# A change to a kernel

A Trainium2 kernel in raw Bass. Each change is traced through the code before it is run; then its result is given, and at the end why.

## The inputs

From the reference program:

~~~python
D_MODEL = 2048
BATCH = 1
SEQ = 256
DEPTH = 1
CTX_LEN = 256
GRID_W = 64
GLA_HEADS = 4
GLA_V_WIDTH = D_MODEL // 2
GLA_K_WIDTH = GLA_V_WIDTH // 2
GLA_HEAD_K = GLA_K_WIDTH // GLA_HEADS
GLA_HEAD_V = GLA_V_WIDTH // GLA_HEADS
GLA_GATE_RANK = 16
GLA_GATE_TEMP = 16.0
GLA_CHUNK = 64
HY_WIDTH = D_MODEL // 2
HY_EMB_DIM = 33
HY_FILTER_HIDDEN = 64
HY_N_INNER = 2
HY_FAST_DECAY = 0.3
HY_SLOW_DECAY = 1.5
HY_DECAY_TARGET = 1e-2
FFN_HIDDEN = ((8 * D_MODEL // 3 + 255) // 256) * 256
NORM_EPS = 1e-6
IN_SIZES = (GLA_K_WIDTH, GLA_K_WIDTH, GLA_V_WIDTH, GLA_GATE_RANK, GLA_GATE_RANK,
            GLA_V_WIDTH, 3 * HY_WIDTH, 2 * D_MODEL)
IN_WIDTH = sum(IN_SIZES)
IN_OFFSETS = tuple(sum(IN_SIZES[:i + 1]) for i in range(len(IN_SIZES) - 1))
CTX_COL_START = IN_SIZES[0]
CTX_COL_END = sum(IN_SIZES[:5])
kernel_name = "hybrid_gla_hyena_dit_layer"
~~~

The reference program's inputs, by name, type and shape:

~~~text
x: float32 [1, 256, 2048]
c: float32 [1, 2048]
ctx: float32 [1, 256, 2048]
c_ctx: float32 [2048]
w_ada: float32 [1, 2048, 12288]
b_ada: float32 [1, 12288]
norm_pre_mix: float32 [1, 2048]
norm_post_mix: float32 [1, 2048]
norm_pre_ffn: float32 [1, 2048]
norm_post_ffn: float32 [1, 2048]
w_in: float32 [1, 2048, 10272]
gla_wg_f: float32 [1, 16, 512]
gla_bg_f: float32 [1, 512]
gla_wg_b: float32 [1, 16, 512]
gla_bg_b: float32 [1, 512]
gla_norm: float32 [1, 256]
hy_short_w: float32 [1, 3, 3072]
hy_short_b: float32 [1, 3072]
hy_emb_w: float32 [1, 33, 64]
hy_emb_b: float32 [1, 64]
hy_mlp_w: float32 [1, 2, 64, 64]
hy_mlp_b: float32 [1, 2, 64]
hy_freq: float32 [1, 3, 64]
hy_out_w: float32 [1, 64, 2048]
hy_skip: float32 [1, 1024]
p_gla: float32 [1, 1024, 2048]
p_hy: float32 [1, 1024, 2048]
w_out: float32 [1, 2048, 2048]
ffn_gate: float32 [1, 2048, 5632]
ffn_up: float32 [1, 2048, 5632]
ffn_down: float32 [1, 5632, 2048]
~~~

## The kernel

This version passes the check below. Parts that the changes do not touch are left out, as marked.

~~~python
import math
from contextlib import ExitStack
import numpy as np
import concourse.bass as bass
from concourse import mybir
D, SEQ, CTX = 2048, 256, 256
HEADS, DK, DV, RANK = 4, 128, 256, 16
KW_, VW_ = HEADS * DK, HEADS * DV
CHUNK, TEMP = 64, 16.0
HY, EMB, HID = 1024, 33, 64
FFN = 5632
EPS = 1e-6
P = 128
KD = D // P
C_Q, C_K, C_V, C_LR = 0, KW_, 2 * KW_, 2 * KW_ + VW_
C_G = C_LR + 2 * RANK
C_ZH = C_G + VW_
C_MG = C_ZH + 3 * HY
K_ID, K_ONE, K_TRI, K_TRC, K_REL, K_FWD = 0, 128, 256, 640, 896, 1408
K_SEL = K_FWD + 1024
K_END = K_SEL + 32
def layer(nc, x, c, ctxt, c_ctx, w_ada, b_ada, n_pre_mix, n_post_mix, n_pre_ffn, n_post_ffn, w_in,
# ... lines 23 to 27 left out
    MUL, ADD, SUB = ALU.mult, ALU.add, ALU.subtract
    es = ExitStack()
    with es:
        def sem(name):
            return es.enter_context(nc.semaphore(name))
        KB = 1024
        O_RAW, O_HI, O_A2, O_ACC, O_GB = 0, 32 * KB, 48 * KB, 56 * KB, 64 * KB
        O_HX, O_RC, O_M, O_C = 72 * KB, 104 * KB, 136 * KB, 192 * KB
        O_COL = O_C + K_END * 4
# ... lines 37 to 40 left out
        es.enter_context(nc.sbuf_tensor("arena", [P, ARENA], u8))
        BASE = nc.sbuf_base - ARENA
        def at(name, off, shape, dt=f32):
            return nc.alloc_sbuf_tensor_at(name, shape, dt, offset=BASE + off)
# ... lines 45 to 51 left out
        hxc = at("hxc", O_HX, [P, 2, KD, 512], f32r)
        hx, hc = hxc[:, 0], hxc[:, 1]
        ada_raw = [at(f"ada_raw{i}", O_M + o * KB, [P, 4, 512]) for i, o in enumerate((0, 8, 48))]
        kvp = at("kvp", O_A2, [P, 12, 512])
        win = at("win", O_HX + 8 * KB, [P, 2, HY])
# ... lines 57 to 60 left out
        kk = at("kk", O_RC + 16 * KB, [P, 2, 2, HY])
        toks = at("toks", O_M + 16 * KB, [P, 4, D])
        outw = at("outw", O_RC + 24 * KB, [HID, D])
        modrow = at("modrow", O_EVC, [P, 512])
        lrq = at("lrq", O_EVC, [P, 512])
        lrw = at("lrw", O_C + K_TRI * 4, [P, KD, 32])
        hdn = at("hdn", O_C + K_TRI * 4 + 2048, [HID, 2, 256])
# ... lines 68 to 73 stand in the diff
        mlpw = at("mlpw", O_RAW + 5 * KB + 256, [HID, 2, HID])
        vrow1 = at("vrow1", O_RAW + 8 * KB, [P, P])
# ... lines 76 to 91 left out
        ssq = at("ssq", O_RC + 28 * KB, [P, HEADS, SEQ])
# ... lines 93 to 113 left out
        pa = at("pa", O_M + 38 * KB, [P, 2, SEQ])
# ... lines 115 to 126 left out
        cp = at("cp", O_C, [P, K_END])
        col1 = at("col1", O_COL, [P, P])
        col2 = at("col2", O_COL + 512, [P, 112])
        modc = at("modc", O_COL + 960, [P, 6, KD])
# ... lines 131 to 133 left out
        st = at("st", O_COL + 1472, [P, 40])
        eps = at("eps", O_COL + 1632, [P, 1])
# ... lines 136 to 145 left out
        ps = es.enter_context(nc.psum_tensor("ps", [P, 4096], f32))
        def bank(b, n=1):
            return ps[:, 512 * b:512 * (b + n)]
        def halves(b, part):
            return bank(b, 2).rearrange("p (t h n) -> p t h n", t=2, h=2)[:, :, part, :]
        kk_dram = nc.dram_tensor("kk_dram", [P, 4 * HY], f32, kind="Internal").ap()
# ... lines 152 to 158 stand in the diff
        ada_in = [sem(f"ada_in{i}") for i in range(3)]
        ada_mm, ada_rows = sem("ada_mm"), sem("ada_rows")
        ada_cols, ada_mod = sem("ada_cols"), sem("ada_mod")
# ... lines 162 to 169 stand in the diff
        hi_done, lo_done, mm_done = sem("hi_done"), sem("lo_done"), sem("mm_done")
        ev_act, ev_dve, gate_done = sem("ev_act"), sem("ev_dve"), sem("gate_done")
        x_sem = {e: sem(f"step_{e}") for e in "pda"}
        a2_in = [sem(f"a2_in{i}") for i in range(2)]
        a2_done = sem("a2_done")
        s_wgz, s_kks, s_kkl, s_inv = sem("s_wgz"), sem("s_kks"), sem("s_kkl"), sem("s_inv")
        s_row = [sem(f"s_row{i}") for i in range(4)]
        s_x1 = sem("s_x1")
        j_act, j_dve, j_pe = sem("j_act"), sem("j_dve"), sem("j_pe")
        j_cols, j_mod, j_x, w_half = sem("j_cols"), sem("j_mod"), sem("j_x"), sem("w_half")
# ... lines 180 to 188 left out
        c_act, c_dve, c_pe = sem("c_act"), sem("c_dve"), sem("c_pe")
        NKV = 24
        GROUPS = ([("q", i, 4) for i in range(2)] + [("g", i, 4) for i in range(4)]
# ... lines 192 to 194 left out
        UNITS = [(None, "kv", u % 3, u // 3, False) for u in range(NKV)]
# ... lines 196 to 201 left out
        N_GRP = {kind: [n for n, gr in enumerate(GROUPS) if gr[0] == kind] for kind, _, _ in GROUPS}
        def last_unit(n):
# ... lines 204 to 210 stand in the diff
            return 3 + u % 5 if u < NKV else u % RING
        def arrival(u):
# ... lines 213 to 215 left out
        def banks_of(n):
            kind, i, _ = GROUPS[n]
# ... lines 218 to 234 stand in the diff
        def steps_at(u):
            return [n for n, s in enumerate(STEPS) if s[2] == u]
        def upto(table, engine, n):
            return sum(engine in s[-1] for s in table[:n + 1])
        def enter_step(eng, me, table, sems, n):
            order = table[n][-1]
            k = order.index(me)
            for e in (order[:k] if k else "pda"):
                v = upto(table, e, n if k else n - 1)
# ... lines 244 to 254 stand in the diff
        START += [("sine", i, "pda") for i in range(3)]
# ... lines 256 to 269 stand in the diff
            w3 = w_in.rearrange("(k p) n -> p k n", p=P)
            if kind == "kv":
                return w3[:, 2 * q:2 * q + 2, C_K + 512 * i:C_K + 512 * (i + 1)], 2
            if kind in ("q", "g", "zh", "mg"):
                c0 = {"q": C_Q, "g": C_G, "zh": C_ZH, "mg": C_MG}[kind] + 256 * i
# ... lines 275 to 280 left out
        def _(sp):
            for v, r0, nr in ((c, 0, 16), (c_ctx, 16, 16)):
                sp.dma_start(vrow1[r0:r0 + nr, :], v.rearrange("a (r n) -> (a r) n", n=P)
# ... lines 284 to 296 stand in the diff
                    sp.wait_ge(ada_mm, n - 2)
                for c_ in range(2):
# ... lines 299 to 301 left out
            def weight_load(uu):
                if NKV <= uu < NKV + 3:
                    sp.wait_ge(a2_done, 32)
                    sp.wait_ge(ada_cols, NB)
                elif NKV + 3 <= uu < NKV + RING:
                    unit_done(sp, max(u for u in range(NKV) if slot_of(u) == uu - NKV))
                elif uu >= NKV + RING:
                    unit_done(sp, uu - RING)
                elif uu >= 5:
                    unit_done(sp, uu - 5)
                srcw, kt_n = unit_source(uu)
                dst = raw[:, slot_of(uu), :].rearrange("p (k n) -> p k n", k=kt_n)
                sp.dma_start(dst, srcw).then_inc(arrival(uu)[0], 16)
            for n in range(3):
                ada_load(n)
# ... lines 317 to 331 stand in the diff
                weight_load(uu)
            gate3 = w_gate.rearrange("(k p) n -> p k n", p=P)
            up3 = w_up.rearrange("(k p) n -> p k n", p=P)
            with sp.Fori(0, NG // 2) as it:
                for j in range(16):
                    w3 = (gate3, up3)[j // 4 % 2]
                    sp.wait_ge(mm_done, it * 16 + (NM + j - RING + 1))
# ... lines 339 to 342 left out
            with sp.Fori(0, FFN // P // 4) as it:
                for j in range(8):
                    sp.wait_ge(mm_done, it * 8 + (NM + NF + j - RING + 1))
# ... lines 346 to 349 left out
            for t in range(2):
                for hh in range(2):
                    sp.wait_ge(e_dve, 1 + 2 * t + hh)
                    sp.dma_start(out[P * t:P * (t + 1), 1024 * hh:1024 * (hh + 1)],
                                 yo[:, t, 1024 * hh:1024 * (hh + 1)]).then_inc(s_out, 16)
# ... lines 355 to 363 stand in the diff
                    pool.wait_ge(a2_done, a - 1)
                r = a % 32
                if a < 32:
                    c0, k, dst = 3 * D + 1024 * (a // 16), a % 16, a2k[:, a % 2, :]
                else:
# ... lines 369 to 379 stand in the diff
            pool.wait_ge(s_zero, 4)
# ... lines 381 to 398 stand in the diff
                a2_load(a)
# ... lines 400 to 404 left out
            pool.dma_start(grow[:], b_ada[:, 5 * D:6 * D].broadcast_to([P, D])).then_inc(s_row[2], 16)
# ... lines 406 to 410 left out
        def _(act):
            mine = [0]
            def link(ins):
                mine[0] += 1
                ins.then_inc(c_act, 1)
                act.wait_ge(c_act, mine[0])
# ... lines 417 to 426 left out
            def start_step(name, i=0):
                enter_step(act, "a", START, t_sem, startno(name, i))
                done = t_sem["a"]
                if name == "turn":
                    act.wait_ge(s_zero, 3)
                    nc.scalar.activation(cs, col1[:, 0:2 * KD].rearrange("p (a k) -> p a k", a=2),
                                         ACT.Silu).then_inc(done, 1)
# ... lines 434 to 442 stand in the diff
                    unit_done(act, uu - 4)
                nc.scalar.activation(hi[:, uu % 4, :], raw[:, slot_of(uu), :], ACT.Copy
                                     ).then_inc(hi_done, 1)
            def rows(b):
                act.wait_ge(ada_mm, 4 * b + 4)
# ... lines 448 to 490 stand in the diff
                    spectrum(4)
                if b < NB - 1:
                    rows(b + 1)
                    if b == 2:
# ... lines 495 to 501 stand in the diff
                    spectrum(7)
# ... lines 503 to 525 left out
            def step(n):
# ... lines 527 to 545 left out
                elif name == "cum":
# ... lines 547 to 549 left out
                    nc.scalar.activation(em[:].rearrange("p a b n -> p (a b) n"), r, ACT.Exp,
                                         scale=-1.0).then_inc(done, 1)
                elif name == "mix":
                    nc.scalar.activation(ot[:, 2 * i:2 * i + 2, :],
                                         bank(0).rearrange("p (e n) -> p e n", e=2), ACT.Copy)
                    nc.scalar.activation(o2[:], bank(0).rearrange("p (e n) -> p e n", e=2),
# ... lines 556 to 563 stand in the diff
            for uu in range(NKV + 3, NM):
                cut_high(uu)
# ... lines 566 to 675 left out
        def _(dve):
            mine = [0]
            V = nc.vector
            def link(ins):
                mine[0] += 1
                ins.then_inc(c_dve, 1)
                dve.wait_ge(c_dve, mine[0])
# ... lines 683 to 685 left out
            def start_step(name, i=0):
                enter_step(dve, "d", START, t_sem, startno(name, i))
                done = t_sem["d"]
                if name == "turn":
                    if i == 0:
# ... lines 691 to 697 left out
                        link(ins)
                    else:
# ... lines 700 to 706 stand in the diff
                                         MUL, ADD))
                    link(V.tensor_scalar(hdt[:, 1, :], hdt[:, 1, :], -big, None, ADD))
# ... lines 709 to 716 left out
            def filter_part(m):
                i, cols = m // 4, slice(512 * (m // 2 % 2), 512 * (m // 2 % 2 + 1))
                if m == 0:
                    dve.wait_ge(s_win, 32)
                dve.wait_ge(flt_pe, m + 1)
                ins = V.tensor_tensor((filt_f, filt_b)[m % 2][:, cols], bank(7), win[:, i, cols], MUL)
                if m % 2 == 0:
                    ins.then_inc(flt_dve, 1)
                    return
                link(ins)
                if m == 1 or m == 3:
                    link(V.memset(filt_b[0:1, cols], 0.0))
                V.tensor_tensor(filt_e[:, i, cols], filt_f[:, cols], filt_b[:, cols], ADD)
                V.tensor_tensor(filt_o[:, i, cols], filt_f[:, cols], filt_b[:, cols], SUB
                                ).then_inc(flt_dve, 1)
            def a2(a):
                r = a % 32
                dve.wait_ge(a2_in[a % 2], 16 * (a // 2 + 1))
                if a < 32:
                    k, src, dst = a % 16, a2k[:, a % 2, :], acck[:]
                    if a == 16:
                        dve.wait_ge(ada_cols, 5)
                else:
# ... lines 740 to 746 stand in the diff
                        dve.wait_ge(j_cols, 1)
                if k == 0:
                    V.tensor_scalar(dst, src, cs[:, 0, 0:1], None, MUL).then_inc(a2_done, 1)
                else:
# ... lines 751 to 761 stand in the diff
                kt_ = slice(2 * b, 2 * b + 2)
                if b in (4, 7):
                    k0 = 8 * (b // 7)
                    V.tensor_tensor(modc[:, 5, k0:k0 + 8], bank(6)[:, 16:24],
                                    col1[:, B_SH2 + k0:B_SH2 + k0 + 8], ADD)
                V.tensor_tensor(modc[:, 2:4, kt_], m[:, 0], modb[:, 0, :, kt_], ADD)
# ... lines 768 to 793 stand in the diff
                        (vl, vc)[s_][:, t, 512 * (g_ - 1):512 * g_]
                V.tensor_tensor(dst, bank(idx % 4), part, ADD).then_inc(kv_ev, 1)
            def cut_low(uu):
                V.tensor_tensor(lo[:, slot_of(uu), :], raw[:, slot_of(uu), :],
                                hi[:, uu % 4, :].bitcast(f32), SUB).then_inc(lo_done, 1)
            def unit_low(uu):
                dve.wait_ge(hi_done, uu + 1)
# ... lines 801 to 836 stand in the diff
                dve.wait_ge(ev_act, n + 1)
# ... lines 838 to 841 left out
                elif kind in ("g", "mg"):
                    if kind == "g":
                        dve.wait_ge(x_sem["p"], upto(STEPS, "p", stepno("ctxs")))
                    dst = (g if kind == "g" else mg)[:, 2 * i:2 * i + 2]
                    V.tensor_tensor(dst, halves(b, 0), evc[:], ADD).then_inc(ev_dve, 1)
                elif kind == "zh":
                    link(V.tensor_tensor(evc[:], halves(b, 0), evc[:], ADD))
                    part, tile0 = i // 4, 2 * (i % 4)
                    dst = (x0[:, tile0:tile0 + 2], u_[:, tile0:tile0 + 2], zc[:])[part]
# ... lines 851 to 1107 left out
            def finish_tile(t):
# ... lines 1109 to 1116 left out
                for half in range(2):
                    cols = slice(1024 * half, 1024 * (half + 1))
# ... lines 1119 to 1132 left out
        def _(pe):
            mm, turn = nc.tensor.matmul, nc.tensor.transpose
            def start_step(name, i=0):
# ... lines 1136 to 1142 stand in the diff
                    pe.wait_ge(s_vec, 16 * 7)
                    turn(bank(5)[:, 0:112], vrow2[:], ident[0:112, 0:112]).then_inc(done, 1)
# ... lines 1145 to 1151 stand in the diff
                    pe.wait_ge(t_sem["a"], upto(START, "a", startno("sine", 2)))
                else:
                    pe.wait_ge(flt_dve, m)
                i, c0 = m // 4, HY * (m % 2) + 512 * (m // 2 % 2)
                mm(bank(7), hdn[:, 0, P * i:P * (i + 1)], outw[:, c0:c0 + 512], start=True, stop=True
                   ).then_inc(flt_pe, 1)
            def spectrum(m):
                if m == 0:
                    pe.wait_ge(s_fwd, 16)
                    pe.wait_ge(flt_dve, 8)
# ... lines 1162 to 1164 left out
                src = (filt_e, filt_o)[k]
# ... lines 1166 to 1169 left out
            def ada_unit(n):
                pe.wait_ge(ada_in[n % 3], 32 * (n // 3 + 1))
                if n >= 4 and n % 4 == 0:
                    pe.wait_ge(ada_mod, n // 4)
                for q in range(4):
                    ins = mm(bank(6)[32 * q:32 * q + 32, :], csp[:, 4 * (n % 4) + q, :],
                             ada_raw[n % 3][:, q, :], start=(n % 4 == 0), stop=(n % 4 == 3),
                             tile_position=(0, 32 * q))
                ins.then_inc(ada_mm, 1)
            def columns(b):
                pe.wait_ge(ada_rows, b + 1)
                for r in range(4):
                    ins = mm(bank(6)[:, 2 * r:2 * r + 2], modrow[:, P * r:P * (r + 1)], sel[:, 0:2],
                             start=True, stop=True)
                if b in (4, 7):
                    pe.wait_ge(a2_done, 16 * (1 + b // 7))
                    for j in range(8):
# ... lines 1187 to 1197 stand in the diff
            def rank_products(m):
# ... lines 1199 to 1205 stand in the diff
                             lrw[:, k, :], toks[:, :, P * k:P * (k + 1)], start=(m == 0),
                             stop=(m == 3), tile_position=(0, 32 * q))
# ... lines 1208 to 1212 left out
            def token_products(b, feat, t, k, uu, c0, first, last):
                h_, l_ = feat[:, k, P * t:P * (t + 1)], feat[:, k, 256 + P * t:256 + P * (t + 1)]
                w_h, w_l = hi[:, uu % 4, c0:c0 + 512], lo[:, slot_of(uu), c0:c0 + 512]
                mm(bank(b), h_, w_h, start=first, stop=False)
# ... lines 1217 to 1233 stand in the diff
                n, kind, i, q, _ = UNITS[uu]
                b = banks_of(n)
                if q == 0:
# ... lines 1237 to 1239 left out
                    if kind == "p" and i == 0:
                        for e in "pda":
                            if e != "p":
                                pe.wait_ge(x_sem[e], upto(STEPS, e, stepno("red")))
# ... lines 1244 to 1250 left out
                elif kind == "p":
                    feat, bb = (ohl, b) if q < 2 else (yhl, b + 2)
# ... lines 1253 to 1265 left out
            def step(n):
                name, i, _, order = STEPS[n]
# ... lines 1268 to 1274 stand in the diff
                    for q in range(4):
                        ins = mm(bank(q), ones, acc[:, 512 * q:512 * (q + 1)], start=True, stop=True)
# ... lines 1277 to 1283 left out
                elif name == "ctxw":
                    pe.wait_ge(s_tri, 16)
                    for d in range(2):
                        for t in range(2):
                            far = 1 - t if (t == 0) == (d == 0) else None
                            cols = slice(512 * d, 512 * (d + 1))
# ... lines 1290 to 1385 left out
            def head_squares():
                for e in range(2):
                    ins = mm(bank(3)[:, 0:SEQ], ones, o2[:, e, :], start=(e == 0), stop=(e == 1))
                return ins
# ... lines 1390 to 1405 stand in the diff
                    if b == NB - 1:
                        ins.then_inc(mm_done, NKV)
                for idx in range(12):
                    kv_piece(b, idx)
# ... lines 1410 to 1415 stand in the diff
                        else:
# ... lines 1417 to 1559 left out
    win = np.exp(-tt * deltas[None, :]).astype(f)
# ... lines 1561 to 1592 left out
~~~

## The check

Each version is built for the chip and then run in the instruction-level simulator with its race detector on. The run must end, and the outputs must be finite and agree with the reference within bounds. A version can fail by a data race, a semaphore race, a deadlock, NaN or inf, wrong values, a read of memory that it has not written, or a refusal by the build. The simulator fills memory that was never written with NaN and refuses most reads of bytes that still belong to an earlier tile.

## Change 1, to the kernel above

~~~diff
--- before.py
+++ after.py
@@ -68,6 +68,7 @@
         a2k = at("a2k", O_RAW, [P, 2, 1024])
         acck = at("acck", O_RAW + 8 * KB, [P, 1024])
         junk = at("junk", O_GB, [P, D])
+        junkc = at("junkc", O_HX + 16 * KB, [P, D])
         hdt = at("hdt", O_RAW, [HID, 4, 256])
         ztile = at("ztile", O_RAW + 4 * KB, [EMB, 256])
         embw = at("embw", O_RAW + 5 * KB, [EMB, HID])
@@ -152,7 +153,7 @@
         s_emb, s_fwd = sem("s_emb"), sem("s_fwd")
         s_vec = sem("s_vec")
         s_zero = sem("s_zero")
-        s_x, s_ctx = sem("s_x"), sem("s_ctx")
+        s_x, s_ctx = sem("s_x"), [sem(f"s_ctx{i}") for i in range(2)]
         s_rms, s_norm = sem("s_rms"), sem("s_norm")
         s_lrw, s_tri = sem("s_lrw"), sem("s_tri")
         s_win = sem("s_win")
@@ -162,8 +163,8 @@
         turned, evt_done, hx_done = sem("turned"), sem("evt_done"), sem("hx_done")
         flt_pe, flt_dve = sem("flt_pe"), sem("flt_dve")
         spec_pe, spec_act = sem("spec_pe"), sem("spec_act")
-        kv_pe, kv_ev = sem("kv_pe"), sem("kv_ev")
-        s_id, s_vec1 = sem("s_id"), sem("s_vec1")
+        kv_pe, kv_ev, kv_ev0 = sem("kv_pe"), sem("kv_ev"), sem("kv_ev0")
+        s_id, s_vec0, s_vec1 = sem("s_id"), sem("s_vec0"), sem("s_vec1")
         t_sem = {e: sem(f"start_{e}") for e in "pda"}
         kvw_in = [sem(f"kvw_in{i}") for i in range(5)]
         w_in_s = [sem(f"w_in{i}") for i in range(RING)]
@@ -204,7 +205,7 @@
             return NKV + sum(cnt for _, _, cnt in GROUPS[:n + 1]) - 1
         def unit_done(eng, u):
             if u < NKV:
-                eng.wait_ge(kv_pe, 4 * (u + 1))
+                eng.wait_ge(kv_pe, 4 * (u + 1) if u >= 3 else 8 + 2 * u)
             else:
                 eng.wait_ge(mm_done, u + 1)
         def slot_of(u):
@@ -218,17 +219,18 @@
             if kind in ("p", "w"):
                 return 4 * (i % 2)
             return 4 + 2 * (n % 2)
-        STEPS = [("lrsum", 0, 25, "apd"), ("decay", 1, 30, "pad"), ("ctxw", 0, 32, "pad"),
-                 ("ctxs", 0, 34, "pa"), ("decay", 0, 37, "pad"), ("kstate", 0, 39, "pad"),
-                 ("kturn", 0, 41, "pad")]
+        STEPS = [("lrsum", 0, 25, "apd"), ("decay", 1, 27, "pad"), ("ctxw", 0, 32, "pad"),
+                 ("ctxs", 0, 35, "pa"), ("decay", 0, 37, "pad"), ("kstate", 0, 42, "pad"),
+                 ("kturn", 0, 44, "pad")]
         for h in range(HEADS):
-            STEPS += [("cum", h, 43 + 8 * h, "pad"), ("score", h, 46 + 8 * h, "pd"),
-                      ("mix", h, 49 + 8 * h, "pa")]
-        STEPS += [("sumsq", 0, 76, "pda"), ("onorm", 0, 78, "d"), ("onorm", 1, 80, "d"),
-                  ("onorm", 2, 82, "d"), ("onorm", 3, 84, "d"), ("uturn", 0, 87, "pa")]
-        STEPS += [("dft", i, 93 + 5 * i, "pd") for i in range(4)]
-        STEPS += [("idft", 0, 114, "pd"), ("idft", 1, 118, "pd"), ("red", 0, 121, "pd"),
-                  ("cut", 0, 124, "d"), ("row", 0, 127, "d"), ("cut", 1, 133, "d")]
+            STEPS += [("cum", h, 46 + 8 * h, "pad"), ("score", h, 49 + 8 * h, "pd"),
+                      ("mix", h, 52 + 8 * h, "pa")]
+        STEPS += [("sumsq", 0, 79, "pda"), ("onorm", 0, 81, "d"), ("gsilu", 0, 82, "a"),
+                  ("onorm", 1, 83, "d"), ("gsilu", 1, 84, "a"), ("onorm", 2, 85, "d"),
+                  ("onorm", 3, 87, "d"), ("uturn", 0, 90, "pa")]
+        STEPS += [("dft", i, 96 + 5 * i, "pd") for i in range(4)]
+        STEPS += [("idft", 0, 117, "pd"), ("idft", 1, 121, "pd"), ("red", 0, 124, "pd"),
+                  ("cut", 0, 127, "d"), ("row", 0, 130, "d"), ("cut", 1, 136, "d")]
         PLACE = {(0, 0): 0, (0, 2): 1, (1, 1): 2, (1, 2): 3, (0, 1): 4, (1, 0): 5}
         def stepno(name, i=0):
             return next(n for n, s in enumerate(STEPS) if s[:2] == (name, i))
@@ -244,11 +246,11 @@
                 if v and (k or e != me):
                     eng.wait_ge(sems[e], v)
         A2_CHUNK = [3, 2, 4, 5]
-        A2_KV = [(5, 7), (3, 7, 11), (0, 2, 4, 6, 9, 11), (0, 2, 3, 4, 6, 11), (0, 2, 3, 4, 6, 11),
-                 (0, 2, 3, 4, 6, 11), (0, 2, 3), ()]
-        A2_AT = ([28 + int(2.4 * a) for a in range(24)] + [96 + 2 * a for a in range(8)]
-                 + [131 + 2 * a for a in range(14)] + [160 + 6 * a for a in range(5)]
-                 + [193 + 2 * a for a in range(13)])
+        A2_KV = [(), (8, 10, 11), (0, 2, 3, 4, 6, 10, 11), (0, 2, 3, 4, 5, 6, 10, 11),
+                 (0, 2, 3, 4, 6, 11), (0, 2, 3, 6, 11), (0, 2, 5), ()]
+        A2_AT = ([28 + int(2.4 * a) for a in range(19)] + [99 + 2 * a for a in range(13)]
+                 + [134 + 2 * a for a in range(13)] + [160 + 6 * a for a in range(5)]
+                 + [198 + int(1.6 * a) for a in range(14)])
         def a2_at(u):
             return [32 + a for a, v in enumerate(A2_AT) if v == u]
         START = [("turn", 0, "pda"), ("turn", 1, "pd")]
@@ -256,14 +258,25 @@
         def startno(name, i=0):
             return next(n for n, s in enumerate(START) if s[:2] == (name, i))
         NB = 8
-        AFTER = [{1: "a", 3: "at", 5: "a", 8: "a", 9: "c"}, {0: "a", 1: "at", 3: "a", 6: "a", 8: "c"}]
-        AFTER += [{0: "a", 1: "at", 2: "a", 5: "a", 7: "c"} for _ in range(NB - 3)] + [{}]
-        MOD_AT = [9, 8] + [7] * (NB - 3)
-        FILT_AFTER = [{1: 0, 4: 1, 7: 2, 10: 3}, {0: 4, 2: 5, 4: 6, 6: 7}] + [{}] * (NB - 2)
-        SPEC_AFTER = {0: 0, 1: 1, 2: 2, 3: 3, 4: 4, 6: 5, 8: 6, 10: 7}
+        AFTER = [{1: "a", 4: "x", 5: "a", 7: "at", 8: "a", 9: "c"},
+                 {0: "a", 1: "at", 3: "a", 5: "a", 7: "c", 10: "a"}]
+        AFTER += [{0: "a", 1: "t", 3: "a", 5: "a", 7: "c", 10: "a"} for _ in range(NB - 4)]
+        AFTER += [{0: "a", 1: "t", 3: "a", 5: "a", 7: "c"}, {}]
+        MOD_AT = 7
+        FILT_AFTER = [{6: 0, 8: 1, 10: 2, 11: 3}, {0: 4, 2: 5, 4: 6, 6: 7}] + [{}] * (NB - 2)
+        SPEC_AFTER = {0: 0, 1: 1, 2: 2, 3: 3, 4: 4, 6: 5, 8: 6, 9: 7}
         LR_BEFORE = {3: 0, 4: 1, 5: 2, 7: 3}
         def nth_unit(b, idx):
-            return 4 * (b + 1) + sum(AFTER[b].get(i, "").count("a") for i in range(idx))
+            return 4 * (b + 1) + (b > 1) + sum(AFTER[b].get(i, "").count("a") for i in range(idx))
+        def piece(b, idx):
+            if b:
+                return idx // 4, idx // 2 % 2, idx % 2
+            return idx // 2 % 3, idx // 6, idx % 2
+        def parts_out(eng, n):
+            if n <= 12:
+                eng.wait_ge(kv_ev0, n)
+            else:
+                eng.wait_ge(kv_ev, n - 12)
         block = es.enter_context(nc.Block())
         def unit_source(u):
             n, kind, i, q, last = UNITS[u]
@@ -284,13 +297,7 @@
                              ).then_inc(s_vec1, 16)
             for c0, c1 in ((K_ID, K_ONE + P), (K_SEL, K_END)):
                 sp.dma_start(cp[:, c0:c1], k_pack[:, c0:c1]).then_inc(s_id, 16)
-            for v, r0, nr in ((b_ada[:, 0:2 * D], 32, 32), (b_ada[:, 3 * D:5 * D], 64, 32),
-                              (n_pre_mix, 96, 16), (n_pre_ffn, 112, 16)):
-                sp.dma_start(vrow1[r0:r0 + nr, :], v.rearrange("a (r n) -> (a r) n", n=P)
-                             ).then_inc(s_vec1, 16)
-            for t0, t, landed in ((0, x, s_x), (2, ctxt, s_ctx)):
-                sp.dma_start(toks[:, t0:t0 + 2, :], t.rearrange("(t p) n -> p t n", p=P)
-                             ).then_inc(landed, 16)
+            sp.dma_start(toks[:, 0:2, :], x.rearrange("(t p) n -> p t n", p=P)).then_inc(s_x, 16)
             ada = w_ada[:, 0:2 * D].rearrange("(k p) (c n) -> p k c n", p=P, c=2)
             def ada_load(n):
                 if n >= 3:
@@ -317,15 +324,22 @@
             weight_load(0)
             ada_load(3)
             weight_load(1)
+            for t in range(2):
+                sp.dma_start(toks[:, 2 + t, :], ctxt[P * t:P * (t + 1), :]).then_inc(s_ctx[t], 16)
             weight_load(2)
             for b in range(NB - 1):
                 for n in range(3):
                     ada_load(4 * b + 4 + n)
-                for g_ in range(2):
-                    weight_load(3 * b + 3 + g_)
+                    if b == 0 and n == 1:
+                        sp.dma_start(outw[:], out_w).then_inc(s_win, 16)
+                weight_load(3 * b + 3)
+                if b == 0:
+                    sp.dma_start(win[:], k_win.rearrange("(t p) n -> p t n", p=P)
+                                 ).then_inc(s_win, 16)
                 ada_load(4 * b + 7)
+                weight_load(3 * b + 4)
                 weight_load(3 * b + 5)
-                if b == 0:
+                if b == 1:
                     sp.dma_start(lrw[:], w_in.rearrange("(k p) n -> p k n", p=P)
                                  [:, :, C_LR:C_LR + 2 * RANK]).then_inc(s_lrw, 16)
             for uu in range(NKV, NM):
@@ -355,9 +369,10 @@
             sp.wait_ge(s_out, 64)
         @block.gpsimd
         def _(pool):
-            pool.dma_start(outw[:], out_w).then_inc(s_win, 16)
-            pool.dma_start(win[:], k_win.rearrange("(t p) n -> p t n", p=P)).then_inc(s_win, 16)
-            pool.dma_start(cp[:, K_FWD:K_SEL], k_pack[:, K_FWD:K_SEL]).then_inc(s_fwd, 16)
+            for v, r0, nr in ((b_ada[:, 0:2 * D], 32, 32), (b_ada[:, 3 * D:5 * D], 64, 32),
+                              (n_pre_mix, 96, 16), (n_pre_ffn, 112, 16)):
+                pool.dma_start(vrow1[r0:r0 + nr, :], v.rearrange("a (r n) -> (a r) n", n=P)
+                               ).then_inc(s_vec0, 16)
             ada = w_ada.rearrange("(k p) n -> p k n", p=P)
             def a2_load(a):
                 if a >= 2:
@@ -369,11 +384,18 @@
                     c0, k, dst = D * A2_CHUNK[a // 32] + 1024 * (r % 2), r // 2, a2raw[:, a % 2, :]
                 pool.dma_start(dst, ada[:, k, c0:c0 + 1024]).then_inc(a2_in[a % 2], 16)
             pool.wait_ge(t_sem["a"], upto(START, "a", startno("sine", 2)))
-            for a in range(13):
+            pool.wait_ge(kv_pe, 12)
+            pool.dma_start(cp[:, K_FWD:K_SEL], k_pack[:, K_FWD:K_SEL]).then_inc(s_fwd, 16)
+            kk_half = kk[:].rearrange("p a b n -> p a (b n)")
+            for a in range(6):
+                a2_load(a)
+            pool.wait_ge(spec_act, 4)
+            pool.dma_start(kk_dram[:, 0:2 * HY], kk_half[:, 0]).then_inc(s_kks, 16)
+            for a in range(6, 9):
                 a2_load(a)
             pool.wait_ge(spec_act, 8)
-            pool.dma_start(kk_dram, kk[:].rearrange("p a b n -> p (a b n)")).then_inc(s_kks, 16)
-            for a in range(13, 32):
+            pool.dma_start(kk_dram[:, 2 * HY:4 * HY], kk_half[:, 1]).then_inc(s_kks, 16)
+            for a in range(9, 32):
                 a2_load(a)
             pool.wait_ge(kv_pe, 12 * (NB - 1) + 1)
             pool.dma_start(cp[:, K_TRI:K_FWD], k_pack[:, K_TRI:K_FWD]).then_inc(s_tri, 16)
@@ -381,18 +403,20 @@
             for dst, srcw in ((wgz[0:RANK, 0:KW_], wg_f), (wgz[RANK:2 * RANK, KW_:2 * KW_], wg_b),
                               (wgz[32:33, 0:KW_], bg_f), (wgz[32:33, KW_:2 * KW_], bg_b)):
                 pool.dma_start(dst, srcw).then_inc(s_wgz, 16)
-            pool.wait_ge(kv_ev, 12 * NB)
-            for a in range(32, 56):
+            pool.wait_ge(kv_ev, 12 * (NB - 1))
+            for a in range(32, 51):
                 a2_load(a)
             for e in "pda":
                 pool.wait_ge(x_sem[e], upto(STEPS, e, stepno("onorm", 3)))
-            pool.wait_ge(s_kks, 16)
+            pool.wait_ge(s_kks, 32)
             pool.dma_start(kk2[:].rearrange("p a b n -> p (a b n)"), kk_dram).then_inc(s_kkl, 16)
             pool.dma_start(inv[:], k_inv.rearrange("k p n -> p k n")).then_inc(s_inv, 16)
-            for a in range(56, 64):
+            for a in range(51, 59):
                 a2_load(a)
             pool.wait_ge(x_sem["d"], upto(STEPS, "d", stepno("dft", 3)))
             pool.dma_start(grow[:], b_ada[:, 2 * D:3 * D].broadcast_to([P, D])).then_inc(s_row[0], 16)
+            for a in range(59, 64):
+                a2_load(a)
             pool.wait_ge(x_sem["p"], upto(STEPS, "p", stepno("red")))
             pool.dma_start(acc[:], n_post_mix.broadcast_to([P, D])).then_inc(s_row[1], 16)
             for a in range(64, 84):
@@ -434,9 +458,22 @@
                 else:
                     nc.scalar.activation(hdn[:, i % 2, :], hdt[:, 3, :], ACT.Sin).then_inc(done, 1)
             def square(t):
-                act.wait_ge(s_ctx if t >= 2 else s_x, 16)
-                link(nc.scalar.activation(junk[:], toks[:, t, :], ACT.Square,
+                if t < 2:
+                    act.wait_ge(s_x, 16)
+                else:
+                    act.wait_ge(s_ctx[t - 2], 16)
+                link(nc.scalar.activation((junk if t < 2 else junkc)[:], toks[:, t, :], ACT.Square,
                                           accum_out=st[:, t:t + 1]))
+            def rms(s_):
+                nc.scalar.activation(st[:, 4 + 2 * s_:6 + 2 * s_], st[:, 2 * s_:2 * s_ + 2], ACT.Sqrt,
+                                     bias=eps[:, 0:1], scale=1.0 / D).then_inc(s_rms, 1)
+            def ready(func):
+                nc.scalar.activation(st[:, 39:40], eps[:, 0:1], func)
+            def kv_copy(idx):
+                g_, s_, t = piece(0, idx)
+                act.wait_ge(kv_pe, idx + 1)
+                nc.scalar.activation(kvp[:, 11 - (4 * g_ + 2 * s_ + t), :], bank(idx % 4), ACT.Copy
+                                     ).then_inc(kv_ev0, 1)
             def cut_high(uu):
                 act.wait_ge(*arrival(uu))
                 if uu >= 4:
@@ -448,43 +485,76 @@
                 if b:
                     act.wait_ge(ada_cols, b)
                 nc.scalar.activation(modrow[:], bank(6), ACT.Copy).then_inc(ada_rows, 1)
+            def affine(k, s_, dst):
+                return nc.scalar.activation(
+                    dst.rearrange("p (t n) -> p t n", t=2) if dst.ndim == 2 else dst,
+                    bank(4 + k % 2)[:, 256 * s_:256 * (s_ + 1)].rearrange("p (t n) -> p t n", t=2),
+                    ACT.Identity, bias=modc[:, 2 + s_, k:k + 1], scale=modc[:, s_, k:k + 1])
+            def first_modulate(k, s_):
+                act.wait_ge(turned, 2 * s_ + k + 1)
+                act.wait_ge(ada_mod, 1)
+                affine(k, s_, toks[:, 2 * s_:2 * s_ + 2, P * k:P * (k + 1)]).then_inc(evt_done, 1)
             def modulate(k):
-                act.wait_ge(turned, k + 1)
+                act.wait_ge(turned, k + 3)
                 act.wait_ge(ada_mod, k // 2 + 1)
+                if k == 4:
+                    act.wait_ge(flt_dve, 8)
+                if k == 8:
+                    act.wait_ge(s_kks, 32)
                 for s_ in range(2):
-                    ins = nc.scalar.activation(
-                        toks[:, 2 * s_:2 * s_ + 2, P * k:P * (k + 1)],
-                        bank(4 + k % 2)[:, 256 * s_:256 * (s_ + 1)].rearrange("p (t n) -> p t n", t=2),
-                        ACT.Identity, bias=modc[:, 2 + s_, k:k + 1], scale=modc[:, s_, k:k + 1])
+                    affine(k, s_, toks[:, 2 * s_:2 * s_ + 2, P * k:P * (k + 1)])
+                    ins = affine(k, s_, hxc[:, s_, k, 0:256])
                 ins.then_inc(evt_done, 1)
             def spectrum(m):
                 act.wait_ge(spec_pe, m + 1)
                 i, k, half = m // 4, m // 2 % 2, m % 2
                 nc.scalar.activation(kk[:, i, k, 512 * half:512 * (half + 1)], bank(7), ACT.Copy
                                      ).then_inc(spec_act, 1)
+            act.wait_ge(s_zero, 2)
+            ready(ACT.Silu)
             start_step("turn")
             square(0)
             square(1)
+            rms(0)
+            ready(ACT.Sin)
             start_step("sine", 0)
-            square(2)
-            square(3)
-            start_step("sine", 1)
-            nc.scalar.activation(st[:, 4:8], st[:, 0:4], ACT.Sqrt, bias=eps[:, 0:1],
-                                 scale=1.0 / D).then_inc(s_rms, 1)
-            start_step("sine", 2)
             cut_high(0)
             rows(0)
-            modulate(0)
-            modulate(1)
+            start_step("sine", 1)
             cut_high(1)
+            first_modulate(0, 0)
+            first_modulate(1, 0)
+            square(2)
+            kv_copy(0)
+            square(3)
             cut_high(2)
-            for b in range(NB):
+            rms(1)
+            for idx in (1, 2, 3):
+                kv_copy(idx)
+            first_modulate(0, 1)
+            first_modulate(1, 1)
+            start_step("sine", 2)
+            for idx in (4, 5):
+                kv_copy(idx)
+            cut_high(3)
+            for idx in (6, 7):
+                kv_copy(idx)
+            cut_high(4)
+            kv_copy(8)
+            rows(1)
+            kv_copy(9)
+            modulate(2)
+            modulate(3)
+            kv_copy(10)
+            cut_high(5)
+            kv_copy(11)
+            for b in range(1, NB):
                 cut_high(3 * b + 3)
                 if b == 2:
                     for m in range(3):
                         spectrum(m)
                 cut_high(3 * b + 4)
-                if b in (0, NB - 1):
+                if b == NB - 1:
                     cut_high(3 * b + 5)
                 if b == 2:
                     spectrum(3)
@@ -495,7 +565,6 @@
                         spectrum(5)
                     modulate(2 * b + 2)
                     modulate(2 * b + 3)
-                if 0 < b < NB - 1:
                     cut_high(3 * b + 5)
                 if b == 2:
                     spectrum(6)
@@ -556,8 +625,11 @@
                                          ACT.Square).then_inc(done, 1)
                 elif name == "sumsq":
                     act.wait_ge(ev_dve, N_GRP["g"][-1] + 1)
-                    nc.scalar.activation(ssq[:], ssq[:], ACT.Sqrt, bias=eps[:, 0:1], scale=1.0 / DV)
-                    nc.scalar.activation(g[:], g[:], ACT.Silu).then_inc(done, 1)
+                    nc.scalar.activation(ssq[:], ssq[:], ACT.Sqrt, bias=eps[:, 0:1], scale=1.0 / DV
+                                         ).then_inc(done, 1)
+                elif name == "gsilu":
+                    part = g[:, 4 * i:4 * i + 4]
+                    nc.scalar.activation(part, part, ACT.Silu).then_inc(done, 1)
                 elif name == "uturn":
                     nc.scalar.activation(ut[:].rearrange("p a n -> p (a n)"), bank(0, 4), ACT.Copy
                                          ).then_inc(done, 1)
@@ -700,7 +772,7 @@
                         V.tensor_copy(col2[:], bank(5)[:, 0:112]).then_inc(done, 1)
                 elif name == "sine":
                     big = 1.5 * 2.0 ** 23
-                    link(V.tensor_scalar(hdt[:, 0, :], ps[0:HID, 2048:2304],
+                    link(V.tensor_scalar(hdt[:, 0, :], bank(7)[0:HID, 0:256],
                                          col2[0:HID, L_B + i:L_B + i + 1],
                                          col2[0:HID, L_F + i:L_F + i + 1], ADD, MUL))
                     link(V.tensor_scalar(hdt[:, 1, :], hdt[:, 0, :], 1.0 / (2.0 * math.pi), big,
@@ -740,7 +812,7 @@
                     k, src = r // 2, a2raw[:, a % 2, :]
                     dst = acc[:, 1024 * (r % 2):1024 * (r % 2 + 1)]
                     if r < 2 and a < 64:
-                        dve.wait_ge(kv_ev, 12 * NB)
+                        dve.wait_ge(kv_ev, 12 * (NB - 1))
                     elif r < 2 and a < 96:
                         dve.wait_ge(x_sem["d"], upto(STEPS, "d", stepno("row")))
                     elif r < 2:
@@ -751,11 +823,14 @@
                     dve.wait_ge(a2_done, a if a < 32 else a - 1)
                     V.scalar_tensor_tensor(dst, src, cs[:, 0, k:k + 1], dst, MUL, ADD
                                            ).then_inc(a2_done, 1)
-            def normalize(cols):
-                for t in range(4):
+            def normalize(s_, cols):
+                for t in (2 * s_, 2 * s_ + 1):
                     ins = V.tensor_scalar(toks[:, t, cols], toks[:, t, cols], st[:, 8 + t:9 + t],
                                           None, MUL)
                 ins.then_inc(s_norm, 1)
+            def inverse(s_):
+                dve.wait_ge(s_rms, s_ + 1)
+                link(V.reciprocal(st[:, 8 + 2 * s_:10 + 2 * s_], st[:, 4 + 2 * s_:6 + 2 * s_]))
             def columns(b):
                 dve.wait_ge(ada_cols, b + 1)
                 m = bank(6)[:, 0:8].rearrange("p (h k v) -> p h v k", h=2, v=2)
@@ -768,26 +843,28 @@
                 link(V.tensor_tensor(modc[:, 0:2, kt_], m[:, 1], modb[:, 1, :, kt_], ADD))
                 V.tensor_tensor(modc[:, 0:2, kt_], modc[:, 0:2, kt_], modb[:, 2, :, kt_], MUL
                                 ).then_inc(ada_mod, 1)
+            def first_features(k, s_):
+                dve.wait_ge(evt_done, 2 * s_ + k + 1)
+                src = toks[:, 2 * s_:2 * s_ + 2, P * k:P * (k + 1)]
+                high, low = (hxc[:, s_, k, c0:c0 + 256].rearrange("p (t n) -> p t n", t=2)
+                             for c0 in (0, 256))
+                link(V.tensor_copy(high, src))
+                V.tensor_tensor(low, src, high.bitcast(f32), SUB).then_inc(hx_done, 1)
             def features(k):
-                dve.wait_ge(evt_done, k + 1)
-                if k == 4:
-                    dve.wait_ge(flt_dve, 8)
-                if k == 8:
-                    dve.wait_ge(s_kks, 16)
+                dve.wait_ge(evt_done, k + 3)
                 src = toks[:, :, P * k:P * (k + 1)].rearrange("p (s t) n -> p s t n", s=2)
                 high, low = (hxc[:, :, k, c0:c0 + 256].rearrange("p s (t n) -> p s t n", t=2)
                              for c0 in (0, 256))
-                link(V.tensor_copy(high, src))
                 V.tensor_tensor(low, src, high.bitcast(f32), SUB).then_inc(hx_done, 1)
             def kv_evac(b, idx):
                 p = 12 * b + idx
-                g_, s_, t = idx // 4, idx // 2 % 2, idx % 2
+                g_, s_, t = piece(b, idx)
                 part = kvp[:, 11 - idx, :]
                 dve.wait_ge(kv_pe, p + 1)
-                if b == 0:
-                    V.tensor_copy(part, bank(idx % 4)).then_inc(kv_ev, 1)
-                    return
-                dve.wait_ge(kv_ev, p - 11)
+                if b > 1:
+                    dve.wait_ge(kv_ev, p - 23)
+                elif idx == 0:
+                    dve.wait_ge(kv_ev0, 12)
                 dst = part
                 if b == NB - 1:
                     dst = (kl, kc)[s_][:, t, :] if g_ == 0 else \
@@ -801,36 +878,51 @@
                 cut_low(uu)
             start_step("turn", 0)
             start_step("turn", 1)
-            for i in range(3):
-                start_step("sine", i)
-            dve.wait_ge(s_rms, 1)
-            link(V.reciprocal(st[:, 8:12], st[:, 4:8]))
-            normalize(slice(0, 256))
+            start_step("sine", 0)
+            inverse(0)
+            normalize(0, slice(0, 256))
+            start_step("sine", 1)
             unit_low(0)
-            normalize(slice(256, D))
             columns(0)
-            features(0)
-            features(1)
+            first_features(0, 0)
+            first_features(1, 0)
             unit_low(1)
-            for b in range(NB):
+            start_step("sine", 2)
+            unit_low(2)
+            inverse(1)
+            normalize(1, slice(0, 256))
+            normalize(0, slice(256, D))
+            first_features(0, 1)
+            first_features(1, 1)
+            normalize(1, slice(256, D))
+            unit_low(3)
+            filter_part(0)
+            filter_part(1)
+            columns(1)
+            filter_part(2)
+            features(2)
+            features(3)
+            unit_low(4)
+            filter_part(3)
+            for b in range(1, NB):
                 for idx in range(12):
                     kv_evac(b, idx)
+                    if b == 1 and idx == 0:
+                        unit_low(5)
                     if idx in FILT_AFTER[b]:
                         filter_part(FILT_AFTER[b][idx])
-                    if b == 0 and idx == 1:
-                        unit_low(2)
                     if b == NB - 1 and idx == 1:
-                        dve.wait_ge(kv_ev, 12 * b + 2)
+                        dve.wait_ge(kv_ev, 12 * (b - 1) + 2)
                         V.memset(wgz[:], 0.0).then_inc(s_zero, 1)
-                    if idx in ((3, 6, 8) if b == 0 else (1, 5, 10)):
+                    if idx in (1, 5, 10):
                         unit_low(3 * b + 3 + idx // 4)
                     if idx in A2_KV[b]:
                         a2(sum(len(x_) for x_ in A2_KV[:b]) + A2_KV[b].index(idx))
                     if b < NB - 1:
-                        if idx == MOD_AT[b]:
+                        if idx == MOD_AT:
                             columns(b + 1)
-                        if idx in (MOD_AT[b] + 1, MOD_AT[b] + 2):
-                            features(2 * b + 1 + idx - MOD_AT[b])
+                        if idx in (MOD_AT + 1, MOD_AT + 2):
+                            features(2 * b + 1 + idx - MOD_AT)
             def evac(n):
                 kind, i, cnt = GROUPS[n]
                 b = banks_of(n)
@@ -1136,7 +1228,8 @@
                 enter_step(pe, "p", START, t_sem, startno(name, i))
                 done = t_sem["p"]
                 if name == "turn" and i == 0:
-                    pe.wait_ge(s_vec1, 16 * 6)
+                    pe.wait_ge(s_vec0, 16 * 4)
+                    pe.wait_ge(s_vec1, 16 * 2)
                     pe.wait_ge(s_id, 32)
                     turn(bank(4)[:, 0:P], vrow1[:], ident).then_inc(done, 1)
                 elif name == "turn":
@@ -1145,7 +1238,7 @@
                 elif name == "sine":
                     pe.wait_ge(s_emb, 48)
                     w, v = (embw[:], ztile[:]) if i == 0 else (mlpw[:, i - 1, :], hdn[:, (i - 1) % 2, :])
-                    mm(ps[0:HID, 2048:2304], w, v, start=True, stop=True).then_inc(done, 1)
+                    mm(bank(7)[0:HID, 0:256], w, v, start=True, stop=True).then_inc(done, 1)
             def filter_part(m):
                 if m == 0:
                     pe.wait_ge(s_win, 32)
@@ -1187,11 +1280,15 @@
                         ins = mm(bank(6)[:, 16 + j:17 + j], acck[:, P * j:P * (j + 1)], ones[:, 0:1],
                                  start=True, stop=True)
                 ins.then_inc(ada_cols, 1)
-            def turn_tokens(k):
-                pe.wait_ge(s_norm, 1 if k < 2 else 2)
+            def turn_tokens(k, tiles=range(4)):
                 if k >= 2:
-                    pe.wait_ge(evt_done, k - 1)
-                for t in range(4):
+                    pe.wait_ge(s_norm, 4)
+                    pe.wait_ge(evt_done, k + 1)
+                else:
+                    pe.wait_ge(s_norm, 1 + tiles[0] // 2)
+                    if tiles[0]:
+                        pe.wait_ge(evt_done, k + 1)
+                for t in tiles:
                     ins = turn(bank(4 + k % 2)[:, P * t:P * (t + 1)], toks[:, t, P * k:P * (k + 1)],
                                ident)
                 ins.then_inc(turned, 1)
@@ -1199,7 +1296,7 @@
                 if m == 0:
                     pe.wait_ge(spec_act, 8)
                     pe.wait_ge(s_lrw, 16)
-                pe.wait_ge(evt_done, 4 * m + 4)
+                pe.wait_ge(evt_done, 4 * m + 6)
                 for q in range(4):
                     k = 4 * m + q
                     ins = mm(bank(7)[32 * q:32 * q + 32, :].rearrange("p (t n) -> p t n", t=4),
@@ -1217,17 +1314,17 @@
                 mm(bank(b), h_, w_l, start=False, stop=False)
                 return mm(bank(b), l_, w_h, start=False, stop=last)
             def kv_piece(b, idx):
-                p, uu = 12 * b + idx, 3 * b + idx // 4
-                feat, t = (hx, hc)[idx // 2 % 2], idx % 2
-                if idx == 0:
-                    pe.wait_ge(hx_done, 2 * b + 1)
-                if idx % 4 == 0:
+                g_, s_, t = piece(b, idx)
+                p, uu, feat = 12 * b + idx, 3 * b + g_, (hx, hc)[s_]
+                if t == 0 and (s_ == 0 if b == 0 else idx % 4 == 0):
                     pe.wait_ge(lo_done, uu + 1)
                 if p >= 4:
-                    pe.wait_ge(kv_ev, p - 3)
+                    parts_out(pe, p - 3)
                 for kq in range(2):
-                    if idx == 0 and kq:
-                        pe.wait_ge(hx_done, 2 * b + 2)
+                    if b == 0 and idx % 6 == 0:
+                        pe.wait_ge(hx_done, idx // 3 + kq + 1)
+                    elif idx == 0:
+                        pe.wait_ge(hx_done, 2 * b + kq + 3)
                     ins = token_products(idx % 4, feat, t, 2 * b + kq, uu, 512 * kq, kq == 0, kq == 1)
                 ins.then_inc(kv_pe, 1)
             def unit(uu):
@@ -1268,7 +1365,7 @@
                 enter_step(pe, "p", STEPS, x_sem, n)
                 done = x_sem["p"]
                 if name == "lrsum":
-                    pe.wait_ge(kv_ev, 12 * NB)
+                    pe.wait_ge(kv_ev, 12 * (NB - 1))
                     ins = mm(bank(0)[0:32, :], sel, lrq[:], start=True, stop=True)
                 elif name == "red":
                     pe.wait_ge(a2_done, 64)
@@ -1390,16 +1487,15 @@
             start_step("turn", 0)
             start_step("turn", 1)
             start_step("sine", 0)
+            pe.wait_ge(t_sem["a"], 1)
+            for n in range(3):
+                ada_unit(n)
             start_step("sine", 1)
-            pe.wait_ge(t_sem["a"], 1)
-            ada_unit(0)
-            start_step("sine", 2)
-            ada_unit(1)
-            ada_unit(2)
-            turn_tokens(0)
-            turn_tokens(1)
+            turn_tokens(0, range(2))
+            turn_tokens(1, range(2))
             ada_unit(3)
             columns(0)
+            start_step("sine", 2)
             for b in range(NB):
                 if b in LR_BEFORE:
                     ins = rank_products(LR_BEFORE[b])
@@ -1410,6 +1506,9 @@
                     for what in AFTER[b].get(idx, ""):
                         if what == "a":
                             ada_unit(nth_unit(b, idx))
+                        elif what == "x":
+                            turn_tokens(0, range(2, 4))
+                            turn_tokens(1, range(2, 4))
                         elif what == "t":
                             turn_tokens(2 * b + 2)
                             turn_tokens(2 * b + 3)
~~~

### Trace

1. The hunks in order.
- 68: new `junkc`, 8 KiB at `O_HX + 16 KB`.
- 152, 162: `s_ctx` split in two; new `kv_ev0`, `s_vec0`.
- 204: `unit_done` for u < 3 becomes `8 + 2u`.
- 218, 244, 256: step positions, `gsilu`, a2 tables, `AFTER`, `nth_unit`, `piece`, `parts_out`.
- 284, 317: SP drops four `vrow1` loads, moves the ctx load later, takes `outw` and `win`, loads `lrw` at b == 1.
- 355 to 381: Pool takes `vrow1`; `K_FWD` load behind `kv_pe >= 12`; `kk` stored in halves.
- 434 to 556: ScalarE gains `rms`, `ready`, `kv_copy`, `first_modulate`; `modulate` writes `hxc`.
- 700 to 801: VectorE sine on bank 7, split normalize, `first_features`, `kv_evac` from b = 1.
- 1136 to 1410: TensorE waits renumbered, sine on bank 7, the "x" turns.

2. `junkc`. `hxc` is [P, 2, 16, 512] at 4 bytes: `hx` covers 72 to 104 KiB, `hc` 104 to 136, 2 KiB per k. `win` covers 80 to 88 KiB (hx k = 4..7). `junkc` covers 88 to 96 KiB (hx k = 8..11). Through `hxc`, its first later writer is `modulate(8)`, on ScalarE, after the linked squares. No overlap with `win`.

3. Counters. `evt_done`: `first_modulate` gives 1..4, `modulate(k)` gives k + 3. `features(k)` waits k + 3. `turn_tokens(k)` waits k + 1, which is `modulate(k-2)`, the last reader of that bank; for k = 2 it is 3, `first_modulate(0,1)` on bank 4. `rank_products(m)` waits 4m + 6, `modulate(4m+3)`. `turned` runs 1..4, then k + 3. `hx_done`: idx 0 waits 1, 2; idx 6 waits 3, 4; b = 1 waits 5, 6, `features(2)`, `features(3)`. All agree.

4. `piece(0, idx)`: g = 0,0,1,1,2,2,0,0,1,1,2,2. Unit u is last used at idx 7 + 2u, so `kv_pe` = 8, 10, 12, equal to `8 + 2u`. `kv_copy` writes slot `11 - (4g + 2s + t)`, the slot `11 - idx` that `kv_evac` reads for b ≥ 1. `kv_ev` after piece p is p − 11, so `p - 23` names piece p − 12, and the final count is 84 = 12·7. `parts_out(pe, p-3)` names piece p − 4 on both semaphores.

5. `nth_unit`. b = 0 issues 4, 5, 6, 7 (idx 1, 5, 7, 8). b = 1 issues 8..12. b = 2 starts at 12 + 1 = 13 and ends at 16. b = 6 starts at 29 and issues 29, 30, 31. Every unit runs once. `rows(b+1)` needs `ada_mm >= 4b + 8`, reached at idx 5. Unit 12 at b = 1, idx 10 waits `ada_mod >= 3`, given by `columns(2)` after `kv_evac(1,7)`, which needs only `kv_pe >= 20`.

6. a2 tables. `A2_KV` counts 0+3+7+8+6+5+3 = 32; `A2_AT` 19+13+13+5+14 = 64. `columns(4)` at b = 3, idx 7 needs 16: 10 + 6 (idx 0,2,3,4,5,6) = 16. `a2(16)` at idx 10 waits `ada_cols >= 5`, already given. `columns(7)` needs 32, reached at b = 6, idx 5. `a2k` and `acck` overlap `hdt` and `vrow1`; Pool still waits for ScalarE's sine 2.

7. Deadlock at the start? PE needs `s_norm 1` (VectorE after `rms(0)`, before sine 1), sine 1 needs ScalarE's sine 0, both early. PE's sine 2 needs ScalarE's sine 1, which follows `rows(0)`, needing `ada_unit(3)`, issued before. VectorE's sine 2 needs only PE. "x" after idx 4 needs `s_norm 2`: `rms(1)` follows `kv_copy(0)` and `cut_high(2)`. Idx 4 needs `lo_done 3` and `kv_ev0 1`, both reachable. `cut_high(4)` waits `kv_pe >= 8`; idx 7 needs `kv_copy(3)`. `filter_part(0)` on PE after idx 6 needs ScalarE sine 2, which follows `first_modulate(1,1)`, fed by "x". "at" after idx 7 needs `s_norm 4`, given before `unit_low(3)`. PE's `columns(1)` after idx 9 needs `rows(1)`; PE's filter 1 after idx 8 needs `flt_dve 1`, after `unit_low(3)`, which needs `cut_high(3)` (after `kv_copy(5)`). No cycle appears.

8. Pool against `modulate(8)`. `modulate(8)` sits in ScalarE's b = 3 and waits `s_kks >= 32`. Pool's second store follows `a2_load(8)`, which waits `a2_done >= 7`: a2(6) is at b = 2, idx 4. `spec_act 8` comes at the end of ScalarE's b = 2. Both are met. The two stores share `s_kks`, and only the full 32 is waited on.

9. Does the new ScalarE write into `hc` hit live data? `kk` is 120 to 136 KiB (hc k = 8..15), closed by `s_kks >= 32`. `outw` is 128 to 136 KiB, inside `kk[:, 1]`; `spectrum(4)` follows `flt_dve >= 8`. `win` is closed by `flt_dve >= 8` at k == 4. These are the waits removed from `features`, moved to the new first writer; `features` inherits them through `evt_done`. `filt_*` offsets are left out.

10. Bank 7. Sine i on PE waits the previous step's VectorE count; filter 0 waits ScalarE's sine 2, which waits VectorE's sine 2. Banks 4, 5: `turn_tokens(0, range(2))` follows `s_norm`, after VectorE's `turn` reads. "x" on bank 4 waits `evt_done 1`, bank 5 waits 2. Ordered.

11. `toks`. `normalize(0, 256:)` touches columns disjoint from the first features. `square(2)` reads ctx tiles before `rms(1)`; `normalize(1)` follows `inverse(1)`. `rms` follows linked squares. `s_ctx[i]` carries one DMA each.

12. `hi` ring. `cut_high(4)` overwrites slot 0 after `kv_pe >= 8`; `cut_low(0)` was seen by PE through `lo_done`. `cut_high(5)` waits `kv_pe >= 10`. `cut_high(3b+5)` now runs for every b < 7 after the modulates, waiting unit 3b + 1, `kv_pe >= 12b + 8` for b ≥ 1 (10 for b = 0), reachable.

13. `ready`. It reads `eps` after `s_zero >= 2`; which memset gives which count is left out (683 to 685). `ready(Silu)` and `ready(Sin)` both write `st[:, 39:40]`; between them stand `link(square(0))` waits on ScalarE, which order the first before the second by completion of a later instruction on a FIFO queue. Whether `st[:, 39]` has other users is left out.

14. `lrw` overlays `K_TRI`, not `K_FWD`; `hdn` sits 2048 bytes above it, and `lrw` is 16·32·4 = 2048 bytes, so no overlap.

15. `gsilu`. The `onorm` body is left out. `onorm 0` precedes `gsilu 0`, which covers g tiles 0..3; `gsilu 1` covers 4..7 and precedes `onorm 2`. If `onorm 0` multiplied by `g`, it would read values without Silu; if `onorm i` gates one step later, the order fits. The diff leaves `onorm` unchanged, and before the change all four ran after the Silu. `onorm 1` enters waiting ScalarE up to `gsilu 0`, and `onorm 2` up to `gsilu 1`, which matches a body where step 0 needs only `ssq`. The printed lines do not decide it.

16. `modulate` writes float32r from ScalarE, where VectorE's copy did before. The Trainium skill does not say how ScalarE rounds to float32r. `low` is `src - high`, so the split stays exact; both activations compute the same affine. New semaphores: three.

17. Weighing. No printed line shows a certain fault. The open points are `onorm 0` before `gsilu` (wrong values), the float32r activation output (build), and unseen overlaps (race). The riskiest new access is `affine(k, s_, hxc[:, s_, k, 0:256])`, closed by `act.wait_ge(flt_dve, 8)` and `act.wait_ge(s_kks, 32)`. A pass is expected.

Verdict before the run: it passes the check (chance of passing: 62 in 100).

### Result

The version passed the check.

## Why change 1 passed

A near version failed with a data race:

~~~text
PsumBankConflict: PSUM bank conflict (core 0): DVE READ(ps) and the earlier PE WRITE(ps) both use PSUM bank 4, partitions 0-31, and nothing orders them: the earlier instruction is PE instruction #18 and engine DVE is only synchronized with PE instructions through #16.
Prior Instruction I-5167 :  PE Matmult out=[dt.float32@ps_set+2176:[[4096, 128], [1, 128]]] in=[dt.float32@cp_132_set:[[2464, 128], [1, 128]], dt.float32@toks_66_set+2048:[[8192, 128], [1, 128]]] start_tensor_calc=True stop_tensor_calc=True is_transpose=True tile_size=(128, 128) tile_position=(0, 0)  update:S[turned]++1
[cut]
~~~

From that version to this one:

~~~diff
--- before.py
+++ after.py
@@ -247,6 +247,6 @@
                     eng.wait_ge(sems[e], v)
         A2_CHUNK = [3, 2, 4, 5]
-        A2_KV = [(), (3, 7, 9), (0, 2, 4, 6, 10), (0, 2, 3, 4, 5, 6, 10, 11), (0, 2, 3, 4, 6, 11),
-                 (0, 2, 3, 4, 6, 11), (0, 2, 3, 6), ()]
+        A2_KV = [(), (8, 10, 11), (0, 2, 3, 4, 6, 10, 11), (0, 2, 3, 4, 5, 6, 10, 11),
+                 (0, 2, 3, 4, 6, 11), (0, 2, 3, 6, 11), (0, 2, 5), ()]
         A2_AT = ([28 + int(2.4 * a) for a in range(19)] + [99 + 2 * a for a in range(13)]
                  + [134 + 2 * a for a in range(13)] + [160 + 6 * a for a in range(5)]
@@ -773,5 +773,5 @@
                 elif name == "sine":
                     big = 1.5 * 2.0 ** 23
-                    link(V.tensor_scalar(hdt[:, 0, :], ps[0:HID, 2048:2304],
+                    link(V.tensor_scalar(hdt[:, 0, :], bank(7)[0:HID, 0:256],
                                          col2[0:HID, L_B + i:L_B + i + 1],
                                          col2[0:HID, L_F + i:L_F + i + 1], ADD, MUL))
@@ -1239,5 +1239,5 @@
                     pe.wait_ge(s_emb, 48)
                     w, v = (embw[:], ztile[:]) if i == 0 else (mlpw[:, i - 1, :], hdn[:, (i - 1) % 2, :])
-                    mm(ps[0:HID, 2048:2304], w, v, start=True, stop=True).then_inc(done, 1)
+                    mm(bank(7)[0:HID, 0:256], w, v, start=True, stop=True).then_inc(done, 1)
             def filter_part(m):
                 if m == 0:
@@ -1287,4 +1287,6 @@
                 else:
                     pe.wait_ge(s_norm, 1 + tiles[0] // 2)
+                    if tiles[0]:
+                        pe.wait_ge(evt_done, k + 1)
                 for t in tiles:
                     ins = turn(bank(4 + k % 2)[:, P * t:P * (t + 1)], toks[:, t, P * k:P * (k + 1)],
~~~

The tightest place was PSUM bank 4. The old sine result `ps[0:HID, 2048:2304]` is `bank(4)` (2048 = 4·512), columns 0 to 255. The change moves `turn_tokens(0, range(2))` directly behind PE's `start_step("sine", 1)`, and these transposes write the same bank. Their wait, `s_norm >= 1`, comes from `normalize(0, slice(0, 256))`, which VectorE issues before its own sine 1. In the near version nothing ordered VectorE's read against those transposes. The message fits: a transpose from `toks` into `ps_set+2176` (2048 + 128, tile 1 of k = 0) that increments `turned`. The DVE read is cut from the message, but the PE count identifies it: two `turn` steps, sine 0 and the twelve matmuls of `ada_unit` 0 to 2 are #1 to #15, sine 1 is #16, and the two transposes are #17 and #18. The VectorE read of bank 4 that has waited for PE only through #16 is its sine 1.

Before the change, `s_norm` came after all three VectorE sine steps, which protected bank 4. The passing version moves both sine lines to `bank(7)[0:HID, 0:256]`. Its next PE user, `filter_part(0)`, waits for ScalarE's sine 2.

The rule comes from the message and the Trainium skill, "PSUM — Partial Sum Buffer": two engines on one bank and quadrant at once raise a collision error and give wrong data. The added `pe.wait_ge(evt_done, k + 1)` orders the context turns after ScalarE's `first_modulate` reads; its absence alone was not run.

On a chip. No chip run of this version is shown, and a pass in the simulator leaves that open.

The trace in hindsight. The forecast was right. Step 10 decided it: the sine chain on bank 7 is ordered, and the context turns wait `evt_done` 1 and 2. It never said why the sine had to leave bank 4, and step 17 named the `hxc` write as the riskiest access instead. Step 5 is false in one case: for b = 0, `rows(1)` needs `ada_mm >= 8`, which unit 7 gives after idx 8, not idx 5; the claim holds for b = 1 to 6, and the slip does not touch the verdict. Steps 9 (`filt_*` offsets), 13, 15 and 16 rested on left-out lines or open points; step 15 guessed at the `onorm` body. The pass settles, for the check only, the `gsilu` order, the float32r activation output and the unseen overlaps.

To carry over. When a change reorders start-up steps in raw Bass, convert every raw PSUM column range to its bank number. Then check that a wait ahead of each moved PE write proves the other engine's last read or write of that bank complete.
